# Scheduling cost model gains a shared-port lane and new timings, the SSD skip column is loaded another way, and the DMA scratch is resized

A Trainium2 kernel in Tile, reviewed for correctness before it was run.

## The reference

~~~python
import math
import jax, jax.numpy as jnp
from jax import lax
import numpy as np
D_MODEL = 1024
BATCH = 1
SEQ = 512
DEPTH = 2
CHUNK = 64
Q_BLOCK = 128
ROPE_THETA = 500000.0
EPS = 1e-6
GLA_HEADS = 4
GLA_KEY_DIM = D_MODEL // 2
GLA_VAL_DIM = D_MODEL
GLA_DK = GLA_KEY_DIM // GLA_HEADS
GLA_DV = GLA_VAL_DIM // GLA_HEADS
GLA_LOW_RANK = 16
GLA_GATE_NORMALIZER = 16.0
SSM_D_INNER = 2 * D_MODEL
SSM_HEAD_DIM = 64
SSM_HEADS = SSM_D_INNER // SSM_HEAD_DIM
SSM_GROUPS = 4
SSM_HEADS_PER_GROUP = SSM_HEADS // SSM_GROUPS
SSM_STATE = 128
SSM_CONV_W = 4
SSM_BC_WIDTH = SSM_GROUPS * SSM_STATE
SSM_CONV_DIM = SSM_D_INNER + 2 * SSM_BC_WIDTH
DIFF_HEADS = 8
DIFF_HEAD_DIM = 64
DIFF_V_DIM = 2 * DIFF_HEAD_DIM
DIFF_QK_WIDTH = DIFF_HEADS * 2 * DIFF_HEAD_DIM
DIFF_V_WIDTH = DIFF_HEADS * DIFF_V_DIM
ROT_DIM = DIFF_HEAD_DIM // 4
DIFF_SUBLN_EPS = 1e-5
N_BRANCHES = 3
D_FF = 4 * D_MODEL
IN_SPLITS = (GLA_KEY_DIM, GLA_KEY_DIM, GLA_VAL_DIM, GLA_LOW_RANK, GLA_VAL_DIM,
             SSM_D_INNER, SSM_CONV_DIM, SSM_HEADS,
             DIFF_QK_WIDTH, DIFF_QK_WIDTH, DIFF_V_WIDTH,
             N_BRANCHES * D_MODEL)
IN_COLS = (GLA_KEY_DIM + GLA_KEY_DIM + GLA_VAL_DIM + GLA_LOW_RANK + GLA_VAL_DIM
           + SSM_D_INNER + SSM_CONV_DIM + SSM_HEADS
           + DIFF_QK_WIDTH + DIFF_QK_WIDTH + DIFF_V_WIDTH + N_BRANCHES * D_MODEL)
kernel_name = 'hybrid_gated_gla_ssd_diffattn_trunk'
F32 = jnp.float32
def _rms(x, eps=EPS):
    xf = x.astype(F32)
    return xf * lax.rsqrt(jnp.mean(xf * xf, axis=-1, keepdims=True) + eps)
def rmsnorm(x, g):
    return (_rms(x) * g.astype(F32)).astype(x.dtype)
def _split_points():
    pts = []
    acc = 0
    for s in IN_SPLITS[:-1]:
        acc += s
        pts.append(acc)
    return pts
def segsum(t):
    T = t.shape[-1]
    tr = jnp.broadcast_to(t[..., :, None], t.shape + (T,))
    strict = jnp.tril(jnp.ones((T, T), bool), -1)
    cs = jnp.cumsum(jnp.where(strict, tr, 0.0), axis=-2)
    return jnp.where(jnp.tril(jnp.ones((T, T), bool)), cs, -jnp.inf)
def gla_mixer(q, k, v, gk_low, g_out, w_gk2, b_gk, norm_g):
    bsz, s_len, _ = q.shape
    nc = s_len // CHUNK
    gk = jax.nn.log_sigmoid(gk_low.astype(F32) @ w_gk2.astype(F32) + b_gk.astype(F32)) / GLA_GATE_NORMALIZER
    def to_chunks(t, d):
        return t.astype(F32).reshape(bsz, nc, CHUNK, GLA_HEADS, d).transpose(1, 0, 3, 2, 4)
    qc = to_chunks(q, GLA_DK) * (GLA_DK ** -0.5)
    kc = to_chunks(k, GLA_DK)
    vc = to_chunks(v, GLA_DV)
    bc = jnp.cumsum(to_chunks(gk, GLA_DK), axis=-2)
    causal = jnp.tril(jnp.ones((CHUNK, CHUNK), bool))
    def step(state, inp):
        qi, ki, vi, bi = inp
        o_inter = jnp.einsum('bhcd,bhde->bhce', qi * jnp.exp(bi), state)
        rel = bi[:, :, :, None, :] - bi[:, :, None, :, :]
        decay = jnp.exp(jnp.where(causal[:, :, None], rel, -jnp.inf))
        scores = jnp.einsum('bhid,bhjd,bhijd->bhij', qi, ki, decay)
        o = o_inter + jnp.einsum('bhij,bhje->bhie', scores, vi)
        b_last = bi[:, :, -1:, :]
        state = state * jnp.exp(b_last)[:, :, 0, :, None] + jnp.einsum(
            'bhcd,bhce->bhde', ki * jnp.exp(b_last - bi), vi)
        return state, o
    s0 = jnp.zeros((bsz, GLA_HEADS, GLA_DK, GLA_DV), F32)
    _, o = lax.scan(step, s0, (qc, kc, vc, bc))
    o = o.transpose(1, 0, 3, 2, 4).reshape(bsz, s_len, GLA_HEADS, GLA_DV)
    g = g_out.astype(F32).reshape(bsz, s_len, GLA_HEADS, GLA_DV)
    o = _rms(o) * norm_g.astype(F32) * jax.nn.silu(g)
    return o.reshape(bsz, s_len, GLA_VAL_DIM).astype(q.dtype)
def ssd_mixer(z, xbc, dt_raw, conv_w, conv_b, dt_bias, a_log, d_skip, norm_g):
    bsz, s_len, _ = z.shape
    nc = s_len // CHUNK
    G, R, P, N = SSM_GROUPS, SSM_HEADS_PER_GROUP, SSM_HEAD_DIM, SSM_STATE
    xp = jnp.pad(xbc.astype(F32), ((0, 0), (SSM_CONV_W - 1, 0), (0, 0)))
    conv = conv_b.astype(F32)
    for i in range(SSM_CONV_W):
        conv = conv + xp[:, i:i + s_len, :] * conv_w[i].astype(F32)
    xbc = jax.nn.silu(conv)
    xs = xbc[..., :SSM_D_INNER]
    bm = xbc[..., SSM_D_INNER:SSM_D_INNER + SSM_BC_WIDTH]
    cm = xbc[..., SSM_D_INNER + SSM_BC_WIDTH:]
    dt = jax.nn.softplus(dt_raw.astype(F32) + dt_bias.astype(F32))
    a = -jnp.exp(a_log.astype(F32))
    x_c = xs.reshape(bsz, nc, CHUNK, G, R, P)
    dtc = dt.reshape(bsz, nc, CHUNK, G, R)
    xdt = x_c * dtc[..., None]
    bc = bm.reshape(bsz, nc, CHUNK, G, N)
    cc = cm.reshape(bsz, nc, CHUNK, G, N)
    da = (dtc * a.reshape(G, R)).transpose(0, 3, 4, 1, 2)
    a_cum = jnp.cumsum(da, axis=-1)
    lmat = jnp.exp(segsum(da))
    y_diag = jnp.einsum('bclgn,bcsgn,bgrcls,bcsgrp->bclgrp', cc, bc, lmat, xdt)
    decay_states = jnp.exp(a_cum[..., -1:] - a_cum)
    states = jnp.einsum('bclgn,bgrcl,bclgrp->bcgrpn', bc, decay_states, xdt)
    states = jnp.concatenate([jnp.zeros_like(states[:, :1]), states], axis=1)
    chunk_decay = jnp.exp(segsum(jnp.pad(a_cum[..., -1], ((0, 0), (0, 0), (0, 0), (1, 0)))))
    states = jnp.einsum('bgrzc,bcgrpn->bzgrpn', chunk_decay, states)[:, :-1]
    y_off = jnp.einsum('bclgn,bcgrpn,bgrcl->bclgrp', cc, states, jnp.exp(a_cum))
    y = y_diag + y_off + x_c * d_skip.astype(F32).reshape(G, R)[:, :, None]
    y = y.reshape(bsz, s_len, SSM_D_INNER) * jax.nn.silu(z.astype(F32))
    y = _rms(y.reshape(bsz, s_len, G, SSM_D_INNER // G)).reshape(bsz, s_len, SSM_D_INNER)
    return (y * norm_g.astype(F32)).astype(z.dtype)
def partial_rope(t, cos, sin):
    half = ROT_DIM // 2
    t1 = t[..., :half]
    t2 = t[..., half:ROT_DIM]
    return jnp.concatenate([t1 * cos - t2 * sin, t2 * cos + t1 * sin, t[..., ROT_DIM:]], axis=-1)
def diff_mixer(q, k, v, positions, lq1, lk1, lq2, lk2, norm_g, lambda_init):
    bsz, s_len, _ = q.shape
    nb = s_len // Q_BLOCK
    q = q.astype(F32).reshape(bsz, s_len, DIFF_HEADS, 2, DIFF_HEAD_DIM)
    k = k.astype(F32).reshape(bsz, s_len, DIFF_HEADS, 2, DIFF_HEAD_DIM)
    v = v.astype(F32).reshape(bsz, s_len, DIFF_HEADS, DIFF_V_DIM)
    inv_freq = ROPE_THETA ** (-jnp.arange(0, ROT_DIM, 2, dtype=F32) / ROT_DIM)
    ang = positions.astype(F32)[..., None] * inv_freq
    cos = jnp.cos(ang)[:, :, None, None, :]
    sin = jnp.sin(ang)[:, :, None, None, :]
    q = partial_rope(q, cos, sin)
    k = partial_rope(k, cos, sin)
    lam = (jnp.exp(jnp.sum(lq1.astype(F32) * lk1.astype(F32)))
           - jnp.exp(jnp.sum(lq2.astype(F32) * lk2.astype(F32))) + lambda_init)
    qb = q.reshape(bsz, nb, Q_BLOCK, DIFF_HEADS, 2, DIFF_HEAD_DIM).transpose(1, 0, 3, 4, 2, 5)
    kt = k.transpose(0, 2, 3, 1, 4)
    vt = v.transpose(0, 2, 1, 3)
    key_chunk = jnp.arange(s_len) // CHUNK
    scale = DIFF_HEAD_DIM ** -0.5
    def attend(args):
        q_blk, blk = args
        q_chunk = (blk * Q_BLOCK + jnp.arange(Q_BLOCK)) // CHUNK
        allowed = key_chunk[None, :] <= q_chunk[:, None]
        s = jnp.einsum('bhtqd,bhtkd->bhtqk', q_blk, kt) * scale
        p = jax.nn.softmax(jnp.where(allowed, s, -jnp.inf), axis=-1)
        w = p[:, :, 0] - lam * p[:, :, 1]
        return jnp.einsum('bhqk,bhkd->bhqd', w, vt)
    o = lax.map(attend, (qb, jnp.arange(nb)))
    o = o.transpose(1, 0, 3, 2, 4).reshape(bsz, s_len, DIFF_HEADS, DIFF_V_DIM)
    o = _rms(o, DIFF_SUBLN_EPS) * norm_g.astype(F32) * (1.0 - lambda_init)
    return o.reshape(bsz, s_len, DIFF_V_WIDTH).astype(positions.dtype if False else jnp.result_type(norm_g))
def setup_inputs(seed: int = 0) -> dict:
    key = jax.random.key(seed)
    ks = jax.random.split(key, 32)
    def nrm(k, shape, scale):
        return jax.random.normal(k, shape, F32) * scale
    x = jax.random.normal(ks[0], (BATCH, SEQ, D_MODEL), F32)
    offset = jax.random.randint(ks[1], (BATCH,), 0, 4096, dtype=jnp.int32)
    positions = offset[:, None] + jnp.arange(SEQ, dtype=jnp.int32)[None, :]
    dt = jnp.exp(jax.random.uniform(ks[10], (DEPTH, SSM_HEADS), F32, math.log(1e-3), math.log(1e-1)))
    return {
        'x': x,
        'positions': positions,
        'norm_mix_g': 1.0 + nrm(ks[2], (DEPTH, D_MODEL), 0.01),
        'w_in': nrm(ks[3], (DEPTH, D_MODEL, IN_COLS), D_MODEL ** -0.5),
        'b_gate': nrm(ks[4], (DEPTH, N_BRANCHES * D_MODEL), 0.01),
        'gla_w_gk2': nrm(ks[5], (DEPTH, GLA_LOW_RANK, GLA_KEY_DIM), GLA_LOW_RANK ** -0.5),
        'gla_b_gk': nrm(ks[6], (DEPTH, GLA_KEY_DIM), 0.01),
        'gla_norm_g': 1.0 + nrm(ks[7], (DEPTH, GLA_DV), 0.01),
        'ssm_conv_w': nrm(ks[8], (DEPTH, SSM_CONV_W, SSM_CONV_DIM), SSM_CONV_W ** -0.5),
        'ssm_conv_b': nrm(ks[9], (DEPTH, SSM_CONV_DIM), 0.01),
        'ssm_dt_bias': dt + jnp.log(-jnp.expm1(-dt)),
        'ssm_a_log': jnp.log(jax.random.uniform(ks[11], (DEPTH, SSM_HEADS), F32, 1.0, 16.0)),
        'ssm_d': 1.0 + nrm(ks[12], (DEPTH, SSM_HEADS), 0.01),
        'ssm_norm_g': 1.0 + nrm(ks[13], (DEPTH, SSM_D_INNER), 0.01),
        'diff_lq1': nrm(ks[14], (DEPTH, DIFF_HEAD_DIM), 0.1),
        'diff_lk1': nrm(ks[15], (DEPTH, DIFF_HEAD_DIM), 0.1),
        'diff_lq2': nrm(ks[16], (DEPTH, DIFF_HEAD_DIM), 0.1),
        'diff_lk2': nrm(ks[17], (DEPTH, DIFF_HEAD_DIM), 0.1),
        'diff_norm_g': 1.0 + nrm(ks[18], (DEPTH, DIFF_V_DIM), 0.01),
        'w_br_gla': nrm(ks[19], (DEPTH, GLA_VAL_DIM, D_MODEL), GLA_VAL_DIM ** -0.5),
        'w_br_ssm': nrm(ks[20], (DEPTH, SSM_D_INNER, D_MODEL), SSM_D_INNER ** -0.5),
        'w_br_diff': nrm(ks[21], (DEPTH, DIFF_V_WIDTH, D_MODEL), DIFF_V_WIDTH ** -0.5),
        'w_out': nrm(ks[22], (DEPTH, D_MODEL, D_MODEL), D_MODEL ** -0.5),
        'norm_mlp_g': 1.0 + nrm(ks[23], (DEPTH, D_MODEL), 0.01),
        'w_mlp_up': nrm(ks[24], (DEPTH, D_MODEL, D_FF), D_MODEL ** -0.5),
        'w_mlp_down': nrm(ks[25], (DEPTH, D_FF, D_MODEL), D_FF ** -0.5),
        'norm_final_g': 1.0 + nrm(ks[26], (D_MODEL,), 0.01),
    }
def reference(x, positions, norm_mix_g, w_in, b_gate, gla_w_gk2, gla_b_gk, gla_norm_g,
              ssm_conv_w, ssm_conv_b, ssm_dt_bias, ssm_a_log, ssm_d, ssm_norm_g,
              diff_lq1, diff_lk1, diff_lq2, diff_lk2, diff_norm_g,
              w_br_gla, w_br_ssm, w_br_diff, w_out, norm_mlp_g, w_mlp_up, w_mlp_down,
              norm_final_g):
    bsz, s_len, _ = x.shape
    pts = _split_points()
    for l in range(DEPTH):
        h = rmsnorm(x, norm_mix_g[l])
        proj = h @ w_in[l]
        (a_q, a_k, a_v, a_gk, a_g, b_z, b_xbc, b_dt,
         c_q, c_k, c_v, gate_logits) = jnp.split(proj, pts, axis=-1)
        y_gla = gla_mixer(a_q, a_k, a_v, a_gk, a_g, gla_w_gk2[l], gla_b_gk[l], gla_norm_g[l])
        y_ssm = ssd_mixer(b_z, b_xbc, b_dt, ssm_conv_w[l], ssm_conv_b[l], ssm_dt_bias[l],
                          ssm_a_log[l], ssm_d[l], ssm_norm_g[l])
        lambda_init = 0.8 - 0.6 * math.exp(-0.3 * l)
        y_diff = diff_mixer(c_q, c_k, c_v, positions, diff_lq1[l], diff_lk1[l], diff_lq2[l],
                            diff_lk2[l], diff_norm_g[l], lambda_init)
        gates = jax.nn.sigmoid((gate_logits + b_gate[l]).astype(F32))
        gates = gates.reshape(bsz, s_len, N_BRANCHES, D_MODEL).astype(x.dtype)
        mixed = (gates[:, :, 0] * (y_gla @ w_br_gla[l])
                 + gates[:, :, 1] * (y_ssm @ w_br_ssm[l])
                 + gates[:, :, 2] * (y_diff.astype(x.dtype) @ w_br_diff[l]))
        x = x + mixed @ w_out[l]
        h = rmsnorm(x, norm_mlp_g[l])
        x = x + jnp.square(jax.nn.relu(h @ w_mlp_up[l])) @ w_mlp_down[l]
    return rmsnorm(x, norm_final_g)
_first_inputs = setup_inputs
def setup_inputs(seed=0):
    import zlib
    import numpy as np
    out = dict(_first_inputs(seed))
    spreads = {}
    factors = {'norm_mix_g': 3.727,
     'b_gate': 8.0,
     'gla_b_gk': 8.0,
     'gla_norm_g': 30.759,
     'ssm_conv_b': 30.304,
     'ssm_d': 64.0,
     'ssm_norm_g': 64.0,
     'diff_norm_g': 64.0,
     'norm_mlp_g': 17.586,
     'norm_final_g': 31.711,
     'diff_lk1': 3.432}
    for name, (base, spread) in spreads.items():
        noise = np.random.default_rng([zlib.crc32(name.encode()), seed]).standard_normal(out[name].shape)
        drawn = base * np.exp(spread * noise) if base else spread * noise
        out[name] = __import__('jax').numpy.asarray(drawn.astype(out[name].dtype))
    for name, factor in factors.items():
        out[name] = (out[name] * factor).astype(out[name].dtype)
    return out
_narrow_inputs = setup_inputs
def setup_inputs(seed=0):
    out = dict(_narrow_inputs(seed))
    wider = {'gla_b_gk': 3.24,
     'gla_norm_g': 6.53,
     'ssm_d': 12.0,
     'ssm_norm_g': 8.48,
     'diff_norm_g': 10.18,
     'norm_mlp_g': 4.09,
     'norm_final_g': 6.37}
    for name, times in wider.items():
        mean = out[name].mean()
        out[name] = (mean + times * (out[name] - mean)).astype(out[name].dtype)
    return out
_drawn_inputs = setup_inputs
def setup_inputs(seed=0):
    import zlib
    import numpy as np
    out = dict(_drawn_inputs(seed))
    spreads = {}
    factors = {}
    for name, (base, spread) in spreads.items():
        noise = np.random.default_rng([zlib.crc32(name.encode()), seed]).standard_normal(out[name].shape)
        drawn = base * np.exp(spread * noise) if base else spread * noise
        out[name] = __import__('jax').numpy.asarray(drawn.astype(out[name].dtype))
    for name, factor in factors.items():
        out[name] = (out[name] * factor).astype(out[name].dtype)
    return out
~~~

## The kernel before

This version passed the check below.

Parts that the change does not touch are left out, as marked.

~~~python
import heapq
import math
from contextlib import ExitStack
import numpy as np
import concourse.bass as bass
import concourse.tile as tile
from concourse import mybir
from concourse.masks import make_identity
F32 = mybir.dt.float32
F32R = mybir.dt.float32r
I32 = mybir.dt.int32
U8 = mybir.dt.uint8
AF = mybir.ActivationFunctionType
ALU = mybir.AluOpType
AX = mybir.AxisListType
PSUM = bass.MemoryType.PSUM
DRAM = bass.MemoryType.DRAM
P = 128
S = 512
D = 1024
NT = S // P
KT = D // P
DEPTH = 2
D_FF = 4096
EPS = 1e-6
SUB_EPS = 1e-5
THETA = 500000.0
O_Q, O_K, O_V, O_GK, O_G = 0, 512, 1024, 2048, 2064
O_Z, O_X, O_B, O_C, O_DT = 3088, 5136, 7184, 7696, 8208
O_CQ, O_CK, O_CV, O_GATE = 8240, 9264, 10288, 11312
C_CONVW, C_CONVB = 0, 96
C_MIX, C_MLP, C_BG, C_GK, C_DN, C_SN = 120, 128, 136, 160, 164, 165
N_COLS = 181
NEG = -1.0e30
# ... lines 35 to 37 left out
class Buf:
    def __init__(self, flow, tag, tile_):
        self.flow, self.tag, self.ap, self.rel, self.users = flow, tag, tile_, None, 1
    def free(self):
        assert self.rel is None
        self.users -= 1
        if self.users == 0:
            self.rel = self.flow.model.last(self.ap)
            self.flow.model.gone.add(self.ap.tensor.name)
HOP = 0.22
SLACK, LAG, BACK, AHEAD = 0.4, 0.15, 6.0, 16
POOL_MARGIN = 0.5
QN = 6
LEAD = 2
LAT = {"V": 0.13, "A": 0.1, "G": 0.05}
class Timed:
    def __init__(self, model, eng, real):
        self.model, self.eng, self.real = model, eng, real
    def __getattr__(self, op):
        real = getattr(self.real, op)
        def call(*args, **kw):
            fn = lambda a=args, k=kw: real(*a, **k)
            args = list(args)
            outs = [kw["out"] if "out" in kw else args.pop(0)]
            ins = [v for v in args if isinstance(v, bass.AP)]
            for k, v in kw.items():
                if isinstance(v, bass.AP) and k != "out":
                    (outs if k == "accum_out" else ins).append(v)
            funcs = [v for v in list(args) + list(kw.values()) if isinstance(v, AF)]
            self.model.post(self.model.step(self.eng, op, outs, ins, funcs[0] if funcs else None), fn)
        return call
class Model:
    def __init__(self, flow, nc):
        self.flow = flow
        self.busy = {e: [] for e in "VAGD"}
        self.wr, self.rd, self.base, self.rings = {}, {}, {}, {}
        self.gone, self.banks = set(), set()
        self.pending, self.seq = [], 0
        self.table = None
        self.vector, self.scalar, self.gpsimd = [Timed(self, e, x) for e, x in
                                                 (("V", nc.vector), ("A", nc.scalar), ("G", nc.gpsimd))]
        self.sync = Timed(self, "S", nc.sync)
        self.tensor = nc.tensor
    @staticmethod
    def size(ap):
        n = 1
        for _, c in list(ap.ap)[1:]:
            n *= c
        return n
    def span(self, ap):
        if ap.tensor.name in self.banks:
            return 0, 2048
        dims = [list(x) for x in ap.ap]
        pitch = dims[0][0]
        lo = ap.offset % pitch if pitch else ap.offset
        return lo, lo + sum((c - 1) * abs(st) for st, c in dims[1:])
    def dep(self, table, ap, eng):
        lo, hi = self.span(ap)
        t = 0.0
        for a, b, when, by in table.get(ap.tensor.name, ()):
            if a <= hi and lo <= b and not by == eng == "P":
                t = max(t, when + (HOP if by != eng else LAT.get(eng, 0.0)))
        return t
    def note(self, table, ap, when, eng):
        lo, hi = self.span(ap)
        rows = table.setdefault(ap.tensor.name, [])
        rows[:] = [r for r in rows if not (lo <= r[0] and r[1] <= hi and r[2] <= when)]
        rows.append((lo, hi, when, eng))
    def ready(self, outs, ins, eng):
        t = 0.0
        for x in ins:
            t = max(t, self.dep(self.wr, x, eng), self.base.get(x.tensor.name, 0.0))
            if x.tensor.name in self.banks:
                t = max(t, self.dep(self.rd, x, eng))
        for x in outs:
            t = max(t, self.dep(self.wr, x, eng), self.dep(self.rd, x, eng), self.base.get(x.tensor.name, 0.0))
        return t
    def done(self, outs, ins, eng, when):
        for x in ins:
            assert x.tensor.name not in self.gone, x.tensor.name
            self.note(self.rd, x, when, eng)
        for x in outs:
            self.note(self.wr, x, when, eng)
    def cost(self, eng, op, outs, ins, func):
        n = max(self.size(x) for x in outs[:1] + ins[:1])
        if eng == "V":
            return 0.067 + n / 960 + (0.06 if len(ins) > 2 else 0.0)
        if eng == "G":
            a, b = {"tensor_tensor": (0.14, 0.0021), "tensor_scalar": (0.19, 0.0047), "tensor_copy": (0.12, 0.0033),
                    "memset": (0.04, 0.0008)}.get(op, (0.12, 0.001))
            return a + n * b
        c = 0.09 + n / 1200 + 0.05 * (len(ins) - 1 + len(outs) - 1)
        table = {AF.Ln: "ln", AF.Sin: "sin"}.get(func, "exp")
        if func not in (AF.Copy, AF.Identity, AF.Square) and table != self.table:
            self.table = table
            c += 1.28
        return c
    def step(self, eng, op, outs, ins, func):
        t = max(self.flow.clock - BACK, self.ready(outs, ins, eng))
        if op == "dma_start":
            n = 4 * self.size(outs[0]) * outs[0].shape[0]
            s = self.place("D", t, max(n / 310000.0, 0.05))
            self.done(outs, ins, "D", s + n / 310000.0 + 2.0)
            return s
        c = self.cost(eng, op, outs, ins, func)
        st = self.place(eng, t, c)
        self.done(outs, ins, eng, st + c)
        return st
    def post(self, t, fn):
        self.seq += 1
        heapq.heappush(self.pending, (t, self.seq, fn))
    def flush(self, t):
        while self.pending and self.pending[0][0] < t:
            heapq.heappop(self.pending)[2]()
    def probe(self, eng, t, c):
        rows = self.busy[eng]
        at = 0
        for i, (s, e) in enumerate(rows):
            if t + c <= s:
                break
            t = max(t, e)
            at = i + 1
        return at, t
    def place(self, eng, t, c):
        rows = self.busy[eng]
        while rows and rows[0][1] < self.flow.clock - BACK - 3.0:
            rows.pop(0)
        at, t = self.probe(eng, t, c)
        rows.insert(at, (t, t + c))
        return t
    def sooner(self, op, outs, ins):
        end = {}
        for e in "VG":
            c = self.cost(e, op, outs, ins, None)
            end[e] = self.probe(e, max(self.flow.clock - BACK, self.ready(outs, ins, e)), c)[1] + c
        return self.gpsimd if end["G"] + POOL_MARGIN < end["V"] else self.vector
    def book(self, eng, t, c):
        t = self.place(eng, t, c)
        return eng, (t, t + c)
    def cancel(self, eng, row):
        if row in self.busy[eng]:
            self.busy[eng].remove(row)
    def last(self, ap):
        name = ap.tensor.name
        return max([r[2] for tab in (self.wr, self.rd) for r in tab.get(name, ())], default=self.flow.clock)
    def follow(self, ap, name, bufs):
        ring = self.rings.setdefault(name, [])
        if len(ring) >= bufs:
            self.base[ap.tensor.name] = self.last(ring[-bufs])
            self.gone.add(ring[-bufs].tensor.name)
        ring.append(ap)
class Ring:
    def __init__(self, model, pool, bufs):
        self.model, self.pool, self.bufs = model, pool, bufs
    def tile(self, shape, dt, name, bufs=None):
        bufs = bufs or self.bufs
        t = self.pool.tile(shape, dt, name=name, bufs=bufs)
        self.model.follow(t, name, bufs)
        return t
class Item:
    def __init__(self, blocks, start, body, fin, cond, when, chain):
# ... lines 199 to 201 left out
        for t, _ in start:
            self.need[t] = self.need.get(t, 0) + 1
        self.sums = {"d": self.need.pop("d")}
class Acts:
    def __init__(self, get, when=(), last=None):
        self.get, self.when, self.last, self.users = get, when, last, 0
    def done(self):
        self.users -= 1
        if self.users == 0 and self.last:
            self.last()
class Flow:
    def __init__(self, nc):
        self.nc = nc
        self.clock = 0.0
        self.model = Model(self, nc)
        self.cap, self.pool, self.live = {}, {}, {}
# ... lines 218 to 221 left out
        self.hold = None
        self.booked, self.end = [], 0.0
    def tag(self, name, pool, cap):
        self.cap[name], self.pool[name], self.live[name] = cap, pool, []
    def free_at(self, tag, at):
        return self.cap[tag] - sum(1 for b in self.live[tag] if b.rel is None or b.rel > at)
    def take(self, tag, shape, dt=F32):
        live = self.live[tag]
        held = sum(1 for b in live if b.rel is None)
        assert held < self.cap[tag], tag
        b = Buf(self, tag, self.pool[tag].tile(shape, dt, name=tag, bufs=self.cap[tag]))
        if tag in ("d", "m"):
            self.model.banks.add(b.ap.tensor.name)
        if len(live) >= self.cap[tag]:
            old = min((x for x in live if x.rel is not None), key=lambda x: x.rel)
            self.model.base[b.ap.tensor.name] = old.rel
            live.remove(old)
        live.append(b)
        return b
    def spawn(self, gen):
        self.tasks.append([gen, None])
    def at(self, *aps):
        t = max(self.model.dep(self.model.wr, x, "P") for x in aps)
        return max(self.clock, t) + SLACK + LAG * max(0.0, t - self.clock)
    def ok(self, w, at):
        if w is None:
            return True
        if isinstance(w, (int, float)):
            return w <= at
        if isinstance(w, Event):
            return w.t is not None and w.t <= at
        if isinstance(w, dict):
            return all(self.free_at(t, at) >= n for t, n in w.items())
        return all(self.ok(x, at) for x in w)
    def next_time(self, w):
        if w is None:
            return self.clock
        if isinstance(w, (int, float)):
            return w
        if isinstance(w, Event):
            return w.t if w.t is not None else math.inf
        if isinstance(w, dict):
            r = self.clock
            for t, n in w.items():
                rel = sorted(math.inf if b.rel is None else b.rel for b in self.live[t]
                             if b.rel is None or b.rel > self.clock)
                over = len(rel) + n - self.cap[t]
                if over > 0:
                    r = max(r, rel[over - 1])
            return r
        return max([self.next_time(x) for x in w], default=self.clock)
    def pe(self, out, ins, c):
        m = self.model
        r = m.ready([out], ins, "P")
        self.clock = max(self.clock, r) + c
        m.done([out], ins, "P", self.clock + 0.06)
    def mm(self, out, lhsT, rhs, start, stop):
        n = Model.size(rhs)
        if lhsT.dtype == F32R:
            c = max(0.107, n * 0.000422)
        else:
            m = Model.size(lhsT)
            c = 0.0235 + 4 * max(n, m) * m * 0.00000327 if m < P else 4 * max(n * 0.000419, 0.0535)
        self.pe(out, [lhsT, rhs], c)
        self.model.post(self.clock - c, lambda: self.nc.tensor.matmul(out, lhsT, rhs, start=start, stop=stop))
    def tr(self, out, in_, ident):
        self.pe(out, [in_], 0.109)
        self.model.post(self.clock - 0.109, lambda: self.nc.tensor.transpose(out, in_, ident))
    def refill(self):
        while len(self.queue) < (QN if self.clock > 0.05 else 0 if self.cur else 1) and self.items:
            at = self.clock + 2.6 * len(self.queue)
            for i, it in enumerate(self.items[:AHEAD]):
                if self.ok(it.need, at) and ((it.chain and i == 0) or self.ok((it.cond, it.when), at)):
                    break
            else:
                return
            self.items.remove(it)
            it.held = [None if t == "d" else self.take(t, *a) for t, a in it.start]
            if it.hook:
                it.hook(it)
            for i, b in enumerate(it.blocks):
                self.queue.append((it, i, b()))
            self.stage()
    def spare(self, tag):
        return sum(1 for b in self.live[tag] if b.rel is None) < self.cap[tag]
    def stage(self):
        for r in self.booked:
            self.model.cancel(*r)
        self.booked = []
        end = self.end if self.cur else self.clock + 2.6
        for j, (_, _, w) in enumerate(self.queue):
            if w.block.raw is None:
                if not self.spare("wraw"):
                    return
                w.block.load()
            if w.bufs is None:
                if j < LEAD + (self.cur is None) and self.spare("whi"):
                    w.split()
                else:
                    self.booked += w.book(end)
                    end += 2.6
    def dense(self):
        if self.cur is None:
            self.refill()
            if not self.queue:
                return False
            self.stage()
            it, i, w = self.queue[0]
            if i == 0:
                if not self.ok((it.cond, it.sums), self.clock):
                    self.hold = (it.cond, it.sums)
                    return False
                for j in range(it.sums["d"]):
                    it.held[j] = self.take(*it.start[j][:1], *it.start[j][1])
            self.hold = None
            self.queue.pop(0)
            self.cur = (it, i, it.body(it, i, w.parts_of()), w)
            self.end = self.clock + 2.6
            self.refill()
            self.stage()
        elif not self.queue:
            self.refill()
        if not self.ok(self.hold, self.clock):
            return False
        it, i, gen, w = self.cur
        try:
            self.hold = next(gen)
        except StopIteration:
            self.cur = self.hold = None
            w.free()
            if i == len(it.blocks) - 1:
                it.fin(it)
        return True
    def run(self):
        while True:
            self.model.flush(self.clock - BACK)
            for task in self.tasks:
                if self.ok(task[1], self.clock):
                    try:
                        task[1] = next(task[0])
                    except StopIteration:
                        self.tasks.remove(task)
                    break
            else:
                if self.dense():
                    continue
                if not self.tasks and not self.items and not self.queue and self.cur is None:
                    self.model.flush(math.inf)
                    return
                t = [self.next_time(t[1]) for t in self.tasks]
                if self.cur is not None or self.queue:
                    t.append(self.next_time(self.hold))
                else:
                    t += [self.next_time((i.need, i.cond, i.when)) for i in self.items[:AHEAD]]
                t = min(t)
                assert t < math.inf, "stuck"
                self.clock = max(t, self.clock + 0.01)
class Scratch:
    def __init__(self, k, tag, n, width=S):
        self.bufs = [k.T(tag, (P, width)) for _ in range(n)]
        self.at, self.named, self.width = 0, {}, width
    def tile(self, shape, dt, name):
# ... lines 384 to 393 left out
        if dt != F32:
            ap = ap.bitcast(dt)
        if len(shape) == 3:
            ap = ap.rearrange("p (a b) -> p a b", b=shape[2])
        self.named[name] = ap
# ... lines 399 to 402 left out
class Block:
    def __init__(self, k, srcs, kk, cols):
        self.k, self.srcs, self.kk, self.cols, self.raw = k, srcs, kk, cols, None
    def load(self):
# ... lines 407 to 409 left out
        for s in self.srcs:
            n = s.shape[1]
            self.k.nc.sync.dma_start(v[:, :, o:o + n], s.rearrange("(k p) c -> p k c", p=P))
            o += n
    def parts(self):
        return [lambda h=h: Weight(self.k, self, h) for h in range(2)]
class Weight:
    def __init__(self, k, block, half, users=1):
        self.k, self.block, self.bufs, self.users = k, block, None, users
        self.n = block.kk * block.cols // 2
        self.at = slice(half * self.n, (half + 1) * self.n)
    def split(self):
        self.bufs = [self.k.T(t, (P, S), F32R) for t in ("whi", "wlo")]
        hi, lo = [b.ap[:, :self.n] for b in self.bufs]
        raw = self.block.raw.ap[:, self.at]
        for b in self.bufs:
            b.users = self.users
        self.k.act(hi, raw, AF.Copy)
        self.k.sub(lo, raw, hi, self.k.f.model.sooner("tensor_tensor", [lo], [raw, hi]))
        self.block.raw.free()
    def book(self, t):
        m = self.k.f.model
        a = m.book("A", max(t, m.dep(m.wr, self.block.raw.ap[:, self.at], "A")) + HOP, 0.09 + self.n / 1200)
        return [a, m.book("V", a[1][1] + HOP, 0.067 + self.n / 960)]
    def parts_of(self):
        return [b.ap[:, :self.n].rearrange("p (k c) -> p k c", c=self.block.cols) for b in self.bufs]
    def free(self):
        for b in self.bufs:
            b.free()
class Normed(Acts):
    def __init__(self, k, gcol, uses, apply):
        super().__init__(None, [Event() for _ in range(KT)])
        self.k, self.gcol, self.apply = k, gcol, apply
        self.early, self.r_users = uses, uses + apply
        self.xs, self.r, self.acc, self.evr = [None] * KT, None, None, Event()
        self.xq = self.hq = None
        self.xg = Acts(lambda i: k.part(self.xq, i), [Event() for _ in range(KT)], lambda: k.drop(self.xq))
        self.get = lambda i: k.part(self.hq, i)
        self.last = lambda: k.drop(self.hq)
    def absorb(self, i, x, toks=None):
        k, f = self.k, self.k.f
        if self.acc is None:
# ... lines 452 to 462 left out
    def absorb_first(self, i, ps):
        k, f = self.k, self.k.f
        V = k.nc.vector
# ... lines 466 to 482 left out
    def finish(self):
# ... lines 484 to 491 left out
        self.evr.t = f.at(self.r.ap)
        if not self.apply:
            return
        yield (self.evr.t + 0.05, {"hl": 4, "z4": 4})
# ... lines 496 to 515 left out
    def late(self, fin, cols, at):
        k, f = self.k, self.k.f
        def go(it):
            def task():
                yield self.evr
                ps, t = it.held[0], it.held.pop(at)
                k.nc.vector.tensor_tensor(t.ap[:cols], ps.ap[:cols], self.r.ap[:cols], op=ALU.mult)
                ps.free()
# ... lines 524 to 528 left out
class Trunk:
# ... lines 530 to 547 left out
    def pool(self, name, bufs, **kw):
        return self.ctx.enter_context(self.tc.tile_pool(name=name, bufs=bufs, **kw))
    def act(self, out, in_, func, **kw):
        return self.nc.scalar.activation(out, in_, func, **kw)
    def ring(self, pool, shape, dt, name, bufs=2):
        t = pool.tile(shape, dt, name=name, bufs=bufs)
# ... lines 554 to 559 left out
    def setup(self):
        nc, a, tc = self.nc, self.a, self.tc
        c = self.const
        self.ident = c.tile([P, P], F32, name="ident")
        make_identity(self.tc.nc, self.ident)
        self.ones = c.tile([P, P], F32R, name="one_row")
        self.one_row = self.ones.bitcast(F32)
        nc.gpsimd.memset(self.one_row, 1.0)
        self.xt_dram = [self.dram.tile([KT, P, S], F32, name=f"xt{l}") for l in range(DEPTH)]
        self.low_dram = [self.dram.tile([16, S], F32, name=f"low{l}") for l in range(DEPTH)]
        self.ac_dram = [self.dram.tile([32, S], F32, name=f"acs{l}") for l in range(DEPTH)]
        self.cols = [c.tile([P, N_COLS], F32, name=f"cols{l}") for l in range(DEPTH)]
        self.fcol = c.tile([P, KT], F32, name="fcol")
        self.masks = c.tile([P, 5, 16], U8, name="masks")
        self.ident32 = c.tile([P, 32], F32, name="ident32")
        self.cos = c.tile([P, NT, 8], F32, name="cos")
        self.sin = c.tile([P, NT, 8], F32, name="sin")
    def load_cols(self, l, sp):
        nc, a = self.nc, self.a
        ra, rb, rm = [sp.tile([P, P], F32, name=f"{n}{l}") for n in ("ra", "rb", "rm")]
# ... lines 580 to 601 left out
    def setup_late(self, when):
# ... lines 603 to 609 left out
        for i, b in enumerate((16, 8, 4, 2, 1)):
            n = 64 // b
            mt = sp.tile([P, 64], F32, name=f"mt{i % 2}")
# ... lines 613 to 622 left out
    def more_cols(self, l, when):
# ... lines 624 to 628 left out
        rf = sp.tile([P, P], F32, name="rf")
# ... lines 630 to 640 left out
    def rope_tables(self, sp):
        nc = self.nc
        pi = sp.tile([NT, P], I32, name="pi")
        nc.scalar.dma_start(pi, self.a["positions"].rearrange("o (t p) -> (o t) p", p=P))
        pf = sp.tile([NT, P], F32, name="pf")
# ... lines 646 to 650 left out
        ang = sp.tile([P, NT, 8], F32, name="ang")
# ... lines 652 to 655 left out
        a1 = sp.tile([P, NT, 8], F32, name="a1")
        nc.vector.tensor_copy(a1.bitcast(F32R), ang)
        a2 = sp.tile([P, NT, 8], F32, name="a2")
# ... lines 659 to 668 left out
        turn = sp.tile([P, NT, 8], F32, name="turn")
        pr = sp.tile([P, NT, 8], F32, name="pr")
        rn = sp.tile([P, NT, 8], F32, name="rn")
# ... lines 672 to 689 left out
        for dst, shift in ((self.sin, 0.0), (self.cos, 0.25)):
            yield self.f.at(turn)
            u = sp.tile([P, NT, 8], F32, name="u")
# ... lines 693 to 711 left out
    def item(self, blocks, start, body, fin, acts, cond, chain):
        def end(it):
            fin(it)
            acts.done()
# ... lines 716 to 718 left out
        return it
    def item_a(self, srcs, acts, fin, extra=(), cond=(), cols=P, chain=False):
        f = self.f
        extra = list(extra)
# ... lines 723 to 813 left out
    def rsqrt_small(self, pool, ss, n, mean, eps, post=1.0):
        V = self.nc.vector
        v = pool.tile([P, n], F32, name="rs_v", bufs=2)
        y = pool.tile([P, n], F32, name="rs_y", bufs=2)
        t = pool.tile([P, n], F32, name="rs_t", bufs=2)
# ... lines 819 to 826 left out
    def square_add(self, acc, x, first):
        if first:
            self.act(acc, x, AF.Square)
        else:
            sq = self.ring(self.mx, [P, S], F32, "cth")[:, :self.nc.size(x)]
            self.act(sq, x, AF.Square)
            self.tt(acc, acc, sq, ALU.add)
    def token_rstd(self, acc):
        return self.rstd_of([acc], 1.0 / D)
    def rstd_of(self, parts, mean, post=1.0):
        ps = self.psm()
        nt = self.nc.size(parts[0]) // P
        for t in range(nt):
            for j in range(4):
                rows = slice(j * 32, j * 32 + 32)
                for i, x in enumerate(parts):
                    self.f.mm(ps.ap[rows, t * 32:t * 32 + 32], x[:, t * P + j * 32:t * P + j * 32 + 32],
                              self.one_row[:, :32], i == 0, i == len(parts) - 1)
        r = self.rsqrt_small(self.sm, ps.ap[:, :nt * 32].rearrange("p (t c) -> p t c", c=32)[:, :, 0], nt, mean, EPS, post)
        ps.free()
        return r
    def diagonal(self, r4):
        hi, lo = [self.sm.tile([P, NT], F32R, name=n, bufs=2) for n in ("r_hi", "r_lo")]
# ... lines 850 to 856 left out
    def spread(self, diag):
        bp = self.psm()
        for i, d in enumerate(diag):
            self.f.mm(bp.ap, self.ones, d.ap, i == 0, i == 1)
            d.free()
# ... lines 862 to 865 left out
    def dt_task(self, l, ps, ev):
        nc, a, f = self.nc, self.a, self.f
        sp, lp = self.sm, self.lp
        V = nc.vector
        dtb = sp.tile([32, 1], F32, name="dtb", bufs=1)
        nc.sync.dma_start(dtb, a["ssm_dt_bias"][l].rearrange("(h o) -> h o", o=1))
        alog = sp.tile([32, 1], F32, name="alog", bufs=1)
        nc.sync.dma_start(alog, a["ssm_a_log"][l].rearrange("(h o) -> h o", o=1))
        aneg = sp.tile([32, 1], F32, name="aneg", bufs=1)
        self.act(aneg, alog, AF.Exp)
# ... lines 876 to 878 left out
        V.tensor_copy(ac[:16], ps.ap[32:48])
        nc.sync.dma_start(self.low_dram[l], ac[:16])
        V.tensor_scalar(t, ps.ap[0:32], dtb, None, op0=ALU.add)
        ps.free()
# ... lines 883 to 889 left out
        dt = e
        V.scalar_tensor_tensor(dt, t, 0.0, ln, op0=ALU.max, op1=ALU.add)
        da = u
        V.tensor_scalar(da, dt, aneg, None, op0=ALU.mult)
        for c in range(NT):
            cs = slice(c * P, (c + 1) * P)
            V.tensor_tensor_scan(ac[:, cs], self.one_row[0:32], da[:, cs], 0.0, op0=ALU.mult, op1=ALU.add)
        nc.sync.dma_start(self.ac_dram[l], ac)
        yield (f.at(dt, ac), {"m": 1})
        pt = self.psm()
        pv = pt.ap.rearrange("p (w t h) -> p w t h", w=4, t=NT)
        for i, src in enumerate((dt, ac)):
            for c in range(NT):
                f.tr(pv[:, i, c, :], src[:, c * P:(c + 1) * P], self.ident[:32, :32])
        for x in b:
            x.free()
        self.dtn = lp.tile([P, NT, 32], F32, name="dtn")
        self.acn = lp.tile([P, NT, 32], F32, name="acn")
        self.dec = lp.tile([P, NT - 1, 32], F32, name="dec")
        self.eal = lp.tile([P, NT - 2, 32], F32, name="eal")
        V.tensor_copy(self.acn, pv[:, 1])
        V.tensor_copy(self.dtn, pv[:, 0])
        pt.free()
        yield (f.at(self.acn), {"m": 1})
        pl = self.psm()
        plv = pl.ap[:, :NT * 32].rearrange("p (t h) -> p t h", t=NT)
        f.mm(plv, self.ident[:, P - 1:P].broadcast_to([P, P]), self.acn, True, True)
        self.act(self.eal, plv[:, 1:NT - 1], AF.Exp)
        V.tensor_tensor(self.dec, plv[:, :NT - 1], self.acn[:, :NT - 1], op=ALU.subtract)
        self.act(self.dec, self.dec, AF.Exp)
        pl.free()
        self.dcols = lp.tile([P, 16], F32, name="dcols")
        pairs = a["ssm_d"][l].rearrange("(j i) -> i j", i=2)
        for i in range(2):
            nc.sync.dma_start(self.dcols[i * 64:i * 64 + 64], pairs[i].partition_broadcast(64))
        ev.t = f.at(self.acn, self.ac_dram[l])
    def conv(self, l, ps, ct, dst):
        nc = self.nc
        cols = self.cols[l]
        wc = lambda i: cols[:, C_CONVW + i * 24 + ct:C_CONVW + i * 24 + ct + 1]
        acc = dst.ap
        self.act(acc, ps.ap, AF.Identity, scale=wc(3), bias=cols[:, C_CONVB + ct:C_CONVB + ct + 1])
        for sh in (1, 2, 3):
            nc.vector.scalar_tensor_tensor(acc[:, sh:], ps.ap[:, :S - sh], wc(3 - sh), acc[:, sh:],
                                           op0=ALU.mult, op1=ALU.add)
        ps.free()
        th = self.ring(self.mx, [P, S], F32, "cth")
        self.act(th, acc, AF.Tanh)
        nc.vector.scalar_tensor_tensor(acc, th, 1.0, acc, op0=ALU.add, op1=ALU.mult)
    def ssd_group(self, l, g, h, evdt, quads, evy):
        nc, a, f = self.nc, self.a, self.f
        w = a["w_in"][l]
        V, G = nc.vector, nc.gpsimd
        hs = slice(g * 8, g * 8 + 8)
        st = {"evb": Event(), "evc": Event(), "evx": [Event() for _ in range(4)],
              "evz": [Event() for _ in range(4)], "evcb": Event(), "evbn": Event(),
# ... lines 946 to 949 left out
        def conv_item(c0, ct, key, ev):
            def fin(it):
# ... lines 952 to 956 left out
                ev.t = f.at(it.held[1].ap)
            self.item_a([w[:, c0:c0 + P]], h, fin, extra=pj, chain=g == 0 and key in (0, 1))
        conv_item(O_B + g * P, 16 + g, "b", st["evb"])
        conv_item(O_C + g * P, 20 + g, "c", st["evc"])
# ... lines 961 to 976 left out
        def prep():
# ... lines 978 to 980 left out
            for c in range(NT):
                cs = slice(c * P, (c + 1) * P)
                f.mm(cp.ap[:, cs], bt[:, cs], ct[:, cs], True, True)
            cb = self.T("tt", (P, NT, P))
            self.act(cb.ap, cp.ap.rearrange("p (t c) -> p t c", c=P), AF.Copy)
# ... lines 986 to 992 left out
            for c in range(NT - 1):
                cs = slice(c * P, (c + 1) * P)
                f.tr(bp.ap[:, cs], bt[:, cs], self.ident)
            bn = [self.T("tt", (P, NT - 1, P), F32R) for _ in range(2)]
# ... lines 997 to 1004 left out
        def state():
            for c in range(NT - 1):
                yield ([st["evxd"][c], st["evbn"]] + ([st["evs"][c - 1]] if c else []), {"m": 1, "tt": 2})
                sps = self.psm()
                self.mm3(sps.ap, [x.ap[:, c] for x in st["bn"]], [x.ap for x in st["xd"][c]], True)
                for x in st["xd"][c]:
                    x.free()
# ... lines 1012 to 1122 left out
    def gla_head(self, l, hd, h, slot, evy):
        nc, a, f = self.nc, self.a, self.f
        w = a["w_in"][l]
        V, G = nc.vector, nc.gpsimd
# ... lines 1127 to 1160 left out
        def gates():
# ... lines 1162 to 1189 left out
            elast = self.sm.tile([P, NT, 1], F32, name="elast", bufs=2)
# ... lines 1191 to 1232 left out
        def scores():
# ... lines 1234 to 1245 left out
            sd = self.sm.tile([P, NT, 32], F32, name="sd", bufs=2)
# ... lines 1247 to 1329 left out
        def finish(c, op, done):
            cs = slice(c * P, (c + 1) * P)
            jk = self.ring(self.mx, [P, 256], F32, "cth")
            ss = self.sm.tile([P, 1], F32, name="ss")
# ... lines 1334 to 1359 left out
    def diff_lambda(self, l):
# ... lines 1361 to 1363 left out
        s2 = sp.tile([P, 2], F32, name="lam_s", bufs=1)
# ... lines 1365 to 1371 left out
        nlam = lp.tile([P, 1], F32, name="nlam")
# ... lines 1373 to 1375 left out
        self.dcol = lp.tile([P, 1], F32, name="dcol")
        nc.vector.tensor_scalar(self.dcol, self.cols[l][:, C_DN:C_DN + 1], 1.0 - li, None, op0=ALU.mult)
    def rope(self, x):
        G = self.nc.gpsimd
# ... lines 1380 to 1390 left out
    def diff_pair(self, l, pr, h, slot, evy):
        nc, a, f = self.nc, self.a, self.f
        w = a["w_in"][l]
        V, G = nc.vector, nc.gpsimd
# ... lines 1395 to 1410 left out
        def head(hh):
            hd = pr * 2 + hh
            def turn(i, t0, n):
                tp = self.psm()
                for t in range(n):
# ... lines 1416 to 1428 left out
            rc = self.sm.tile([P, NT, 2], F32, name="rc", bufs=3)
# ... lines 1430 to 1456 left out
            ss = self.sm.tile([P, NT], F32, name="dss", bufs=2)
# ... lines 1458 to 1477 left out
        def step(hh, t, qh, ql, ks, o, rc, ev, pb):
# ... lines 1479 to 1481 left out
            mx = self.sm.tile([P, 2], F32, name="mx")
            sm = self.sm.tile([P, 2], F32, name="smm")
# ... lines 1484 to 1496 left out
            cf = self.sm.tile([P, 1], F32, name="cf")
# ... lines 1498 to 1594 left out
    def layer(self, l, ns, more):
# ... lines 1596 to 1598 left out
        def first():
# ... lines 1600 to 1603 left out
            self.gnr = self.lp.tile([P, 256], F32, name="gnr")
# ... lines 1605 to 1665 left out
    def mlp(self, l, ns, xn, more):
        nc, a, f = self.nc, self.a, self.f
        V = nc.vector
# ... lines 1669 to 1731 left out
    def load_x(self, ns):
# ... lines 1733 to 1744 left out
        for k in range(KT):
# ... lines 1746 to 1749 left out
            if k == 0:
                yield (f.at(rows[0]), {"m": 1})
                turn(0)
            ns.absorb_first(k, pt)
        for row in nat:
            for b in row:
                b.free()
        for i in (1, 2):
            yield (f.at(rows[i]), {"m": 1})
            turn(i)
        sp.free()
class Final:
    def __init__(self, k):
# ... lines 1763 to 1783 left out
    def turn(self, i, x, toks):
# ... lines 1785 to 1787 left out
        b = k.T("tt")
        n = nc.size(x)
        t = b.ap[:, :n]
        nc.vector.tensor_scalar(t, x, k.fcol[:, i:i + 1], None, op0=ALU.mult)
# ... lines 1792 to 1795 left out
        b.free()
        t0 = toks.start // P
        out = self.quads[i // 4][:, t0:t0 + n // P, (i % 4) * P:(i % 4 + 1) * P]
        src = pt.ap[:, :n].rearrange("p (t c) -> p t c", c=P)
        if i == KT - 1:
# ... lines 1801 to 1807 left out
    def store(self, h):
# ... lines 1809 to 1813 left out
        for q in range(2):
            for j in range(2):
# ... lines 1816 to 1819 left out
                else:
                    k.nc.vector.tensor_scalar(v, v, r, None, op0=ALU.mult)
                (k.nc.sync, k.nc.scalar)[j].dma_start(ov[h * 2 + j][:, q * 512:(q + 1) * 512], v)
def emit(tc, a, out, depth=DEPTH):
    with ExitStack() as ctx:
        ctx.enter_context(tc.manual_schedule(engines={getattr(mybir.EngineType, e) for e in ("PE", "Activation", "DVE", "Pool", "SP")}))
        k = Trunk(tc, ctx, a, out)
        k.setup()
        norms = [Normed(k, k.cols[l][:, C_MIX:C_MIX + 8], 5, True) for l in range(depth)] + [Final(k)]
        k.f.spawn(k.load_x(norms[0]))
        for l in range(depth):
            k.layer(l, norms[l], norms[l + 1])
        k.f.run()
_INS = ["x", "positions", "norm_mix_g", "w_in", "b_gate", "gla_w_gk2", "gla_b_gk", "gla_norm_g",
        "ssm_conv_w", "ssm_conv_b", "ssm_dt_bias", "ssm_a_log", "ssm_d", "ssm_norm_g",
        "diff_lq1", "diff_lk1", "diff_lq2", "diff_lk2", "diff_norm_g",
        "w_br_gla", "w_br_ssm", "w_br_diff", "w_out", "norm_mlp_g", "w_mlp_up", "w_mlp_down",
        "norm_final_g"]
def kernel(**inputs):
    import concourse.bacc as bacc
    from concourse.bass_utils import run_bass_kernel_spmd
    nc = bacc.Bacc("TRN2", target_bir_lowering=False, num_devices=1)
    arrays, aps = {}, {}
    for name in _INS:
        arr = np.ascontiguousarray(inputs[name])
        arrays[f"in_{name}"] = arr
        aps[name] = nc.dram_tensor(f"in_{name}", arr.shape, mybir.dt.from_np(arr.dtype),
                                   kind="ExternalInput").ap()
    out = nc.dram_tensor("out_y", (1, S, D), F32, kind="ExternalOutput").ap()
    with tile.TileContext(nc) as tc:
        emit(tc, aps, out)
    r = run_bass_kernel_spmd(nc, [arrays], core_ids=[0])
    return r.results[0]["out_y"]
~~~

## The change

The change brings the build-time cost model closer to the machine. A new lane "L" stands for the SBUF port pair that GpSimd shares with VectorE operations that have two SBUF inputs, and the DMA, ScalarE and fp32r matmul costs are adjusted. The per-head skip factors `ssm_d` are now fetched by one contiguous broadcast DMA into `drow` and de-interleaved into `dcols` by two VectorE copies, replacing two element-strided DMAs. The DMA descriptor scratch is cut to 8192 bytes to leave more SBUF for the kernel.

~~~diff
--- before.py
+++ after.py
@@ -1,6 +1,7 @@
 import heapq
 import math
+from bisect import insort
 from contextlib import ExitStack
 import numpy as np
 import concourse.bass as bass
 import concourse.tile as tile
@@ -68,9 +69,9 @@
         return call
 class Model:
     def __init__(self, flow, nc):
         self.flow = flow
-        self.busy = {e: [] for e in "VAGD"}
+        self.busy = {e: [] for e in "VAGDL"}
         self.wr, self.rd, self.base, self.rings = {}, {}, {}, {}
         self.gone, self.banks = set(), set()
         self.pending, self.seq = [], 0
         self.table = None
@@ -125,9 +126,9 @@
         if eng == "G":
             a, b = {"tensor_tensor": (0.14, 0.0021), "tensor_scalar": (0.19, 0.0047), "tensor_copy": (0.12, 0.0033),
                     "memset": (0.04, 0.0008)}.get(op, (0.12, 0.001))
             return a + n * b
-        c = 0.09 + n / 1200 + 0.05 * (len(ins) - 1 + len(outs) - 1)
+        c = 0.11 + n / 1200 + 0.05 * (len(ins) - 1 + len(outs) - 1)
         table = {AF.Ln: "ln", AF.Sin: "sin"}.get(func, "exp")
         if func not in (AF.Copy, AF.Identity, AF.Square) and table != self.table:
             self.table = table
             c += 1.28
@@ -135,49 +136,59 @@
     def step(self, eng, op, outs, ins, func):
         t = max(self.flow.clock - BACK, self.ready(outs, ins, eng))
         if op == "dma_start":
             n = 4 * self.size(outs[0]) * outs[0].shape[0]
-            s = self.place("D", t, max(n / 310000.0, 0.05))
-            self.done(outs, ins, "D", s + n / 310000.0 + 2.0)
+            s = self.place("D", t, max(n / 310000.0, 0.42))
+            self.done(outs, ins, "D", s + n / 310000.0 + (4.5 if "acs" in ins[0].tensor.name else 2.4))
             return s
         c = self.cost(eng, op, outs, ins, func)
-        st = self.place(eng, t, c)
+        st = self.place(self.lanes(eng, outs, ins), t, c)
         self.done(outs, ins, eng, st + c)
         return st
     def post(self, t, fn):
         self.seq += 1
         heapq.heappush(self.pending, (t, self.seq, fn))
     def flush(self, t):
         while self.pending and self.pending[0][0] < t:
             heapq.heappop(self.pending)[2]()
-    def probe(self, eng, t, c):
-        rows = self.busy[eng]
-        at = 0
-        for i, (s, e) in enumerate(rows):
-            if t + c <= s:
-                break
-            t = max(t, e)
-            at = i + 1
-        return at, t
-    def place(self, eng, t, c):
-        rows = self.busy[eng]
-        while rows and rows[0][1] < self.flow.clock - BACK - 3.0:
-            rows.pop(0)
-        at, t = self.probe(eng, t, c)
-        rows.insert(at, (t, t + c))
+    def lanes(self, eng, outs, ins):
+        if eng == "G":
+            return "GL"
+        two = sum(1 for x in ins if x.tensor.name not in self.banks and self.size(x) == self.size(outs[0])) > 1
+        return "VL" if eng == "V" and two else eng
+    def probe(self, lanes, t, c):
+        while True:
+            t0 = t
+            for e in lanes:
+                for s, end in self.busy[e]:
+                    if t + c <= s:
+                        break
+                    t = max(t, end)
+            if t == t0:
+                return t
+    def place(self, lanes, t, c):
+        for e in lanes:
+            rows = self.busy[e]
+            while rows and rows[0][1] < self.flow.clock - BACK - 3.0:
+                rows.pop(0)
+        t = self.probe(lanes, t, c)
+        for e in lanes:
+            insort(self.busy[e], (t, t + c))
         return t
     def sooner(self, op, outs, ins):
         end = {}
         for e in "VG":
             c = self.cost(e, op, outs, ins, None)
-            end[e] = self.probe(e, max(self.flow.clock - BACK, self.ready(outs, ins, e)), c)[1] + c
+            end[e] = self.probe(self.lanes(e, outs, ins),
+                                max(self.flow.clock - BACK, self.ready(outs, ins, e)), c) + c
         return self.gpsimd if end["G"] + POOL_MARGIN < end["V"] else self.vector
-    def book(self, eng, t, c):
-        t = self.place(eng, t, c)
-        return eng, (t, t + c)
-    def cancel(self, eng, row):
-        if row in self.busy[eng]:
-            self.busy[eng].remove(row)
+    def book(self, lanes, t, c):
+        t = self.place(lanes, t, c)
+        return lanes, (t, t + c)
+    def cancel(self, lanes, row):
+        for e in lanes:
+            if row in self.busy[e]:
+                self.busy[e].remove(row)
     def last(self, ap):
         name = ap.tensor.name
         return max([r[2] for tab in (self.wr, self.rd) for r in tab.get(name, ())], default=self.flow.clock)
     def follow(self, ap, name, bufs):
@@ -277,9 +288,9 @@
         m.done([out], ins, "P", self.clock + 0.06)
     def mm(self, out, lhsT, rhs, start, stop):
         n = Model.size(rhs)
         if lhsT.dtype == F32R:
-            c = max(0.107, n * 0.000422)
+            c = n / 2400 + 0.0135
         else:
             m = Model.size(lhsT)
             c = 0.0235 + 4 * max(n, m) * m * 0.00000327 if m < P else 4 * max(n * 0.000419, 0.0535)
         self.pe(out, [lhsT, rhs], c)
@@ -429,9 +440,9 @@
         self.block.raw.free()
     def book(self, t):
         m = self.k.f.model
         a = m.book("A", max(t, m.dep(m.wr, self.block.raw.ap[:, self.at], "A")) + HOP, 0.09 + self.n / 1200)
-        return [a, m.book("V", a[1][1] + HOP, 0.067 + self.n / 960)]
+        return [a, m.book("VL", a[1][1] + HOP, 0.067 + self.n / 960)]
     def parts_of(self):
         return [b.ap[:, :self.n].rearrange("p (k c) -> p k c", c=self.block.cols) for b in self.bufs]
     def free(self):
         for b in self.bufs:
@@ -918,11 +929,13 @@
         V.tensor_tensor(self.dec, plv[:, :NT - 1], self.acn[:, :NT - 1], op=ALU.subtract)
         self.act(self.dec, self.dec, AF.Exp)
         pl.free()
         self.dcols = lp.tile([P, 16], F32, name="dcols")
-        pairs = a["ssm_d"][l].rearrange("(j i) -> i j", i=2)
+        drow = sp.tile([P, 32], F32, name="drow", bufs=1)
+        nc.sync.dma_start(drow, a["ssm_d"][l].partition_broadcast(P))
         for i in range(2):
-            nc.sync.dma_start(self.dcols[i * 64:i * 64 + 64], pairs[i].partition_broadcast(64))
+            rows = slice(i * 64, i * 64 + 64)
+            V.tensor_copy(self.dcols[rows], drow[rows].rearrange("p (j i) -> p i j", i=2)[:, i])
         ev.t = f.at(self.acn, self.ac_dram[l])
     def conv(self, l, ps, ct, dst):
         nc = self.nc
         cols = self.cols[l]
@@ -1837,9 +1850,10 @@
         "norm_final_g"]
 def kernel(**inputs):
     import concourse.bacc as bacc
     from concourse.bass_utils import run_bass_kernel_spmd
-    nc = bacc.Bacc("TRN2", target_bir_lowering=False, num_devices=1)
+    nc = bacc.Bacc("TRN2", target_bir_lowering=False, num_devices=1,
+                   dynamic_dma_scratch_size=8192)
     arrays, aps = {}, {}
     for name in _INS:
         arr = np.ascontiguousarray(inputs[name])
         arrays[f"in_{name}"] = arr
~~~

## The check

The check is the build for the chip, then a run in the instruction-level simulator with its race detector on. The run must end, and the outputs must be finite and agree with the reference within bounds. The ways it can end:

A. it passes
B. a data race: two accesses to the same memory (SBUF, PSUM or DRAM) that nothing orders, a PSUM bank conflict among them
C. a semaphore race: a wait that different increments can meet, or an increment or clear that is not ordered with a wait and can change what the wait sees
D. deadlock or hang: instructions wait on each other for ever, whether the build finds the cycle, the simulator stops, or the run times out
E. NaN or inf turns up in an output or on the way
F. wrong values: finite, but they differ from the reference by more than the check allows
G. a read of memory that was never written or still holds another tile's data, or an access out of bounds
H. the build refuses the kernel: no space, an operand or instruction that the hardware rules do not allow, or a check of the builder such as low-precision accumulation
I. the chip stops the program with an error

## The review, before the run

Two kinds of edit need separate treatment. The cost model decides when and in what order instructions are emitted, and through `sooner` on which engine some of them run. The `drow`/`dcols` edit and the scratch size alter what the device does.

**Emission order.** `step` still takes `t = max(self.flow.clock - BACK, self.ready(outs, ins, eng))` and records completion at `st + c`. The new `probe` starts at `t` and only moves later, through `t = max(t, end)`. A consumer whose producer `ready` finds is therefore posted later than that producer, and the heap in `post` emits such pairs in dependency order. Every cost stays positive, including `n / 2400 + 0.0135`. Slot reuse goes through `base`, set from the old tile's last use, so a new tile's first write still follows the release. Wrong timings can cost speed but cannot drop a dependency the model tracks, because producers are still emitted first and semaphores come from tile accesses in emitted order.

**`probe` termination.** `t` never decreases and is bounded by the last row's end. The loop leaves when a whole pass changes nothing, at which point the slot fits every lane. Rows are sorted by start and do not overlap, so the early `break` is sound.

**Lane keys.** `busy` has "VAGDL". `lanes` yields "GL", "VL", "V" or "A", and DMAs use "D". `sooner` no longer indexes `[1]`, which matches the scalar result of `probe`. `book` returns its lane string and `cancel` walks it, so the "VL" booking is removed from both lanes.

**`ins[0].tensor.name`.** This would raise if a DMA had no recognised input. Every visible DMA passes a DRAM or tile access pattern as its source, and the model already reads `.tensor`, `.ap` and `.offset` from tiles.

**`drow`.** The DMA writes all 128 × 32 values. `dcols[p, j]` was `ssm_d[2j + i]` with `i = p // 64`. The new source `rearrange("p (j i) -> p i j", i=2)[:, i]` reads element `2j + i` of the row, shape [64, 16], equal to the destination. Rows 0–63 and 64–127 are both written, so no byte of `dcols` is left unset. Source and destination start on the same partition (0 or 64), and dim 0 steps one row.

**`drow` ordering.** DMA to copy is a RAW on the tile. Layer 1 reuses the single buffer, so its DMA must wait for layer 0's two copies, which wait on nothing later. `follow` marks the old tile gone and nothing reads it again. `ev.t` does not include `dcols`, but `ev.t` is only an estimate; readers of `dcols` carry their own dependency on the copies.

**Space.** `drow` costs 128 bytes per partition. The Trainium skill's SBUF page puts the descriptor scratch at 16 KiB per partition, so 8192 gives back more than `drow` takes. The DMA page ties that ring to DMAs issued from GpSimd; the visible DMAs use `nc.sync` and `nc.scalar`. A GpSimd DMA in the unseen parts would have half the ring.

**PSUM.** Bank tiles still use the whole-bank span `0, 2048` and the read-after-read check in `ready`. New timings do not weaken bank ordering.

**Numerics.** `sooner` may send some `raw - hi` subtractions to the other engine, with the same operation and operands. Item order may shift, which at most reorders fp32 sums. The skip values are bit-identical copies.

**Least trust.** The build-time simulation has hard stops: `assert held < self.cap[tag]`, `assert t < math.inf, "stuck"`, and the `gone` check. New costs change how the generators interleave. Raising the DMA floor from 0.05 to 0.42, and the `acs` latency from 2.0 to 4.5, moves waits noticeably. The visible takes are mostly guarded: tasks yield `{"m": 1}` or `{"tt": 2}` first, items check `need` and `sums`, and `stage` checks `spare`. No visible line relies on a particular duration, but many task bodies are not shown.

Chances: A 82%, B 2%, C 1%, D 4%, E 1%, F 3%, G 2%, H 5%, I 0%.

Forecast: A

## The result

The version passed the check. It also gave the right result on a Trainium2 chip.

## Which parts matter

Each of these was run through the same check:

- the change without its part at lines 922 to 1841 (from `pairs = a["ssm_d"][l].rearrange("(j i) -> i j", i=2)`) of the kernel before: passed the check

## Why

**Reordering of the emission.** This is the widest effect of the change. `step` still starts at `max(self.flow.clock - BACK, self.ready(outs, ins, eng))`. `place` can only move that time later. `post` puts the call on a heap keyed by it.

A producer is noted as done at `st + c` with `c` positive, and for an access from another engine whose `span` in the model overlaps the producer's, `dep` never returns less than that. A consumer on another engine whose producer `dep` finds is therefore emitted after that producer whatever positive numbers `cost` returns. New calls never land behind a finished `flush(self.clock - BACK)`, because the start is clamped to that bound.

For matmuls, `pe` advances the clock by `c` and `mm` posts at `self.clock - c`. The new `n / 2400 + 0.0135` thus cancels out of its own start time and only shifts later work. Tile derives the semaphores from the accesses in emitted order, so a wrong estimate costs time. Had `probe` been able to return a time below its argument, a reader could have been emitted before its writer and read unwritten bytes.

**Two-lane booking.** In `probe`, `t` only grows and is never moved beyond the latest row end, so the `while True` loop ends. It returns only after a pass in which no lane moved `t`, so the slot is free in both lanes. `insort` keeps each lane sorted, which the early `break` needs. `book` returns the lane string and `cancel` removes the row from each lane. Removing it from "V" alone would have left stale rows in "L" and could have pushed later GpSimd and two-input work back; a delay alone breaks no dependency. A missing "L" in `"VAGDL"` would have raised a `KeyError` at build.

**Build-time assertions.** `assert held < self.cap[tag]`, `assert t < math.inf, "stuck"` and the `gone` check could have fired under the new interleaving. Both the full change and the run without lines 922 to 1841 built and passed. The new timings therefore satisfy these checks with either form of the skip column.

**The skip column.** The old code put `ssm_d[2j + i]` in row half `i`, column `j`. The new code broadcasts the 32 values to `drow`, then copies `drow[rows].rearrange("p (j i) -> p i j", i=2)[:, i]`, which picks element `2j + i` for 16 values of `j`. Both halves are written, and source and destination start on the same partition, 0 or 64. Writing `"p (i j)"` would have given heads 0–15 to one half and 16–31 to the other: finite but wrong values.

The broadcast DMA and the copies are ordered by the write and read of `drow`. With `bufs=1`, and if `sm` is a `Ring` (its construction is not shown), `follow` gives the second layer's tile a base at the last use of the first, and slot reuse is ordered by the tile release. `ev.t` leaves out `dcols`, but later readers of `dcols` take their time from `dep` on it and their semaphore from the tile access.

**Scratch size.** `dynamic_dma_scratch_size=8192` built, simulated and ran correctly on the chip.

**What is not settled.** The part left out covers the skip column and the `bacc.Bacc` call together. Neither was run alone, nor either of them with the old cost model: not run. How near 8192 bytes is to being too small is not shown, and no timing is shown, so whether the new costs fit better is open.

## On a chip

A simulator pass may leave open whether the smaller scratch holds every descriptor of a GpSimd-issued DMA, if the parts not shown issue one: the Trainium skill, "Debugging Trainium Hangs", lists too many descriptors for that carveout on the Pool queue as a cause of hangs. Here the version also gave the right result on a Trainium2 chip, which answers the question for that run of this kernel but shows no margin.

## The review in hindsight

The forecast of A was right. The deciding step was to split the edits into those that only choose emission times and, through `sooner`, engines, and those that otherwise change device work, and then to show that "`probe` starts at `t` and only moves later". From that, together with the heap key in `post`, the clamp to the flush bound and positive costs, no dependency the model tracks is lost however wrong a cost is. The second deciding step was the index check: old and new columns both hold `ssm_d[2j + i]`, with both row halves written.

The place named least trustworthy, the build-time assertions under new interleavings, was a fair choice. With many task bodies not shown, it was left to the build to close, and both runs shown did so.

The review's argument for matmuls is slightly incomplete. It notes that `n / 2400 + 0.0135` is positive but does not follow `pe` and `mm`, where `c` is added to the clock and taken off again for the post time. That is the line that makes the new cost harmless to a matmul's own start.

## What to carry to other kernels

When a change touches a build-time cost model, check that placement can only delay an instruction past its dependencies and that the emission key keeps producers ahead of consumers. Check also that every cost is positive, that nothing is posted behind what has been flushed, and that the build's own assertions still hold, because the constants still change the interleaving. Check separately that every search loop ends and that a booking made in several lanes is cancelled in all of them. When a strided load is replaced by a contiguous one plus copies, write out the element index of both forms and confirm that every row of the destination is written.
